# A change to a kernel

A Trainium2 kernel in raw Bass. Each change is traced through the code before it is run; then its result is given, and at the end why.

## The inputs

From the reference program:

~~~python
D_MODEL = 1024
BATCH = 1
SEQ = 256
DEPTH = 2
HEAD_DIM = 64
A_Q_HEADS = 8
A_KV_HEADS = 2
A_GROUP = A_Q_HEADS // A_KV_HEADS
WINDOW = 128
BLOCK = 128
ROPE_THETA = 500000.0
ROPE_DIM = HEAD_DIM // 4
A_WIDTH = A_Q_HEADS * HEAD_DIM
KV_WIDTH = A_KV_HEADS * HEAD_DIM
B_GROUPS = 8
B_GROUP_DIM = 64
B_WIDTH = B_GROUPS * B_GROUP_DIM
CHUNK = 128
EVEN_IN_WIDTH = A_WIDTH + 2 * KV_WIDTH + 2 * B_WIDTH
EVEN_MIX_WIDTH = A_WIDTH + B_WIDTH
POOL_WINDOWS = (2, 4, 8, 16)
POOL_GROUPS = len(POOL_WINDOWS)
POOL_WIDTH = D_MODEL
POOL_GROUP_DIM = POOL_WIDTH // POOL_GROUPS
MEM_LEN = 256
X_HEADS = 4
X_HEAD_DIM = D_MODEL // X_HEADS
N_EXPERTS = 16
N_EXPERT_GROUPS = 4
EXPERTS_PER_GROUP = N_EXPERTS // N_EXPERT_GROUPS
TOP_K = 2
D_EXPERT = D_MODEL // 2
ALPHA = (2.0 * DEPTH) ** 0.25
BETA = (8.0 * DEPTH) ** -0.25
LN_EPS = 1e-5
GRID_W = 64
CTX_LEN = 256
N_MIXERS = 3
Q_BLOCK = 128
ROPE_BASE = 10000.0
NORM_EPS = 1e-6
DIFF_DH = 64
DIFF_HEADS = D_MODEL // (2 * DIFF_DH)
def setup_inputs(seed=0):
    out = dict(first_inputs(seed))
    for name, value in second_inputs(seed + 1).items():
        if name != "x":
            out[name + "_2"] = value
    return out
def setup_inputs(seed=0):
    import zlib
    import numpy as np
    out = dict(_drawn_inputs(seed))
    spreads = {}
    factors = {'l0_sinks': 8.0,
     'l0_sgu_ln_b': 5.392,
     'ada_b_2': 3.25,
     'norm1_g_2': 8.0,
     'norm2_g_2': 6.848,
     'diff_q_norm_2': 8.0,
     'diff_k_norm_2': 8.0,
     'diff_lambda_q1_2': 64.0,
     'diff_lambda_k1_2': 64.0,
     'diff_lambda_q2_2': 8.0,
     'diff_lambda_k2_2': 8.0,
     'diff_subln_2': 8.0,
     'gqa_q_norm_2': 8.0,
     'gqa_k_norm_2': 8.0}
    for name, (base, spread) in spreads.items():
        noise = np.random.default_rng([zlib.crc32(name.encode()), seed]).standard_normal(out[name].shape)
        drawn = base * np.exp(spread * noise) if base else spread * noise
        out[name] = jnp.asarray(drawn.astype(out[name].dtype))
    for name, factor in factors.items():
        out[name] = (out[name] * factor).astype(out[name].dtype)
    return out
~~~

## The kernel

This version passes the check below. Parts that the changes do not touch are left out, as marked.

~~~python
from contextlib import ExitStack
import math
import numpy as np
import concourse.bass as bass
from concourse import mybir
F32 = mybir.dt.float32
F32R = mybir.dt.float32r
I32 = mybir.dt.int32
ACT = mybir.ActivationFunctionType
ALU = mybir.AluOpType
AXX = mybir.AxisListType.X
P = 128
# ... lines 13 to 15 left out
KC = D // P
# ... lines 17 to 24 left out
LAMBDA_INIT = 0.8 - 0.6 * math.exp(0.0)
TWO_PI = 2.0 * math.pi
PI_HI, PI_MID = 6.28125, float(np.float32(0.0019350051879882812))
PI_LO = TWO_PI - PI_HI - PI_MID
# ... lines 29 to 35 stand in the diff
def gated_tiles(n_f):
    return n_f + n_f // 2
TOTAL = (2 * 24
         + 12 + 4 + gated_tiles(F_FFN // P) + 2
# ... lines 40 to 47 left out
MOE_AT.append(MOE_AT[0] + MOE_TILES + 5 + 20)
# ... lines 49 to 53 left out
class Count:
# ... lines 55 to 59 left out
    def get(self, name):
        return self.n.get(name, 0)
    def add(self, name, k=1):
        self.n[name] = self.get(name) + k
    def at(self, name, offset=0):
        value = self.get(name) + offset
        return value if self.i is None else self.i * self.stride[name] + value
    def enter(self, i):
        self.i, self.entered = i, dict(self.n)
    def lo(self, n, moe):
        vector, value = lo_count(n)
        if self.i is not None:
# ... lines 72 to 74 left out
    def leave(self, iterations):
        self.i = None
        for name, stride in self.stride.items():
            gone = self.get(name) - self.entered.get(name, 0)
            assert gone in (0, stride), (name, gone)
# ... lines 80 to 83 left out
def build(nc, A, out):
    ctx = ExitStack()
    with ctx:
        def sb(name, shape, dt=F32):
            return ctx.enter_context(nc.sbuf_tensor(name, shape, dt))
        def sem(name):
            return ctx.enter_context(nc.semaphore(name))
# ... lines 91 to 95 left out
        X = sb("X", [P, NT, D])
# ... lines 97 to 104 left out
        PB = sb("PB", [P, 4, 512])
        PT = sb("PT", [P, 2, 4, TOK])
# ... lines 107 to 111 left out
        modcol = sb("modcol", [P, 2, 96])
        affA = sb("affA", [P, KC])
        bc = sb("bc", [P, B_COLS])
# ... lines 115 to 117 left out
        cond = sb("cond", [P, 2, KC])
# ... lines 119 to 121 left out
        lam = sb("lam", [P, 4])
# ... lines 123 to 133 left out
        raw_landed = [sem(f"raw_landed{i}") for i in range(RAW)]
        hi_done = sem("hi_done")
        lo_done = sem("lo_done")
        lo_done_v = sem("lo_done_v")
        tile_used = sem("tile_used")
        wb_full, wb_freed = sem("wb_full"), sem("wb_freed")
        y_freed = sem("y_freed")
        o_full = sem("o_full")
        t_full, t_freed = sem("t_full"), sem("t_freed")
        src_ready = sem("src_ready")
        hi_evac = sem("hi_evac")
        aff_ready = sem("aff_ready")
        stat_ready = sem("stat_ready")
        stat_done = sem("stat_done")
        max_ready, exp_done, p_ready = sem("max_ready"), sem("exp_done"), sem("p_ready")
# ... lines 149 to 155 stand in the diff
        route_ready = sem("route_ready")
        gathered_sems = ["slots_made",
                         "x_full", "x_hi", "x_ready",
                         "map_full", "map_ready",
# ... lines 160 to 163 left out
                         "y_full", "own"]
        gs = [{name: sem(f"l{layer}_{name}") for name in gathered_sems} for layer in range(2)]
        result_ready = sem("result_ready")
        out_done = sem("out_done")
        PBf = PB[:, :, :].rearrange("p a b -> p (a b)")
# ... lines 169 to 182 left out
        silu_buf = PBf[:, 0:512].rearrange("p (s t) -> p s t", s=2)
        he_buf = PBf[:, 512:1024].rearrange("p (s t) -> p s t", s=2)
# ... lines 185 to 188 left out
        onehot = PBf[:, 0:512].rearrange("p (e t s) -> p e t s", e=2, t=NT)
        hid_f32 = PBf[:, 512:640].rearrange("p (e s) -> p e s", e=2)
        hid_silu = PBf[:, 640:768].rearrange("p (e s) -> p e s", e=2)
        gu_rows = PBf[:, 1024:1536].rearrange("p (e n) -> p e n", e=2)
# ... lines 193 to 195 left out
        def gate_of(cnd, layer, part):
            lo = layer * 6 * D + part * D
            return mods_d[cnd:cnd + 1, lo:lo + D].rearrange("a d -> (a d)").partition_broadcast(P)
# ... lines 199 to 201 left out
        for part in (2, 5):
            prm_loads.append([(0, gate_of(1, 0, part))])
        prm_loads.append([(0, (A["l0_sgu_ln_g"], A["l0_sgu_ln_b"]))])
        for layer in (0, 1):
            for n in (1, 2, 3):
                prm_loads.append([(0, rowb(A[f"l{layer}_ln{n}_g"])), (1, rowb(A[f"l{layer}_ln{n}_b"]))])
        for layer in (0, 1):
            for part in (2, 5):
                prm_loads.append([(0, gate_of(0, layer, part))])
# ... lines 211 to 217 left out
        def _(sp):
            c = Count()
            def load(pieces, moe=False):
# ... lines 221 to 225 left out
                elif n >= RAW:
                    sp.wait_ge(tile_used, n + 1 - RAW)
                for dst, src in pieces(raw[:, slot, :]):
                    sp.dma_start(dst, src).then_inc(raw_landed[slot], 16)
# ... lines 230 to 325 left out
        def _(pool):
            c = Count()
            def lo():
                n = c.get("tile")
                if not by_vector(n):
                    pool.wait_ge(hi_done, c.at("tile", 1 - N_MOD))
                    nc.gpsimd.tensor_tensor(w_lo[:, n % RING, :], raw[:, n % RAW, :],
                                            w_hi[:, n % RING, :].bitcast(F32), ALU.subtract).then_inc(lo_done, 1)
# ... lines 334 to 351 left out
        def _(pe):
# ... lines 353 to 379 left out
            def transpose_src(n=1):
                c.add("src", n)
                pe.wait_ge(src_ready, c.get("src"))
            def to_at(src):
                for t in range(NT):
                    transpose_src()
                    for h in range(2):
                        bank = wb_wait()
                        for j in range(4):
                            k = 4 * h + j
                            ins = pe.transpose(bank[:, j * P:(j + 1) * P], src[:, t, k * P:(k + 1) * P], ident[:, :])
                        ins.then_inc(wb_full, 1)
                at_wait()
# ... lines 393 to 417 left out
            def gated(n_f, moe=False):
# ... lines 419 to 428 left out
                def dn(first, last):
# ... lines 430 to 433 left out
                    for j in range(2):
                        for t in range(NT):
                            s_hi = he_hi[:, f0 + j, t * P:(t + 1) * P]
                            s_lo = he_lo[:, f0 + j, t * P:(t + 1) * P]
                            for n in range(2):
                                at = j * D + n * 512
                                ins = parts(PS[:, 2 * ((pair + n) % 2) + t, :], s_hi, s_lo, hi[:, at:at + 512],
                                            lo[:, at:at + 512], first and j == 0, last and j == 1)
# ... lines 442 to 445 left out
                def step(first=False):
                    gu()
                    gu()
                    dn(first, False)
# ... lines 450 to 458 left out
            def attention(n, s_groups, scores, n_chunks, pv):
# ... lines 460 to 474 left out
                for it in range(n + 3):
                    if it < n:
                        for g in range(s_groups):
                            bank = wb_wait()
                            scores(it, g, bank).then_inc(wb_full, 1)
# ... lines 480 to 487 left out
                return PS[:, 2 * pair, :]
            def to_cols(srcs):
                for at in range(0, len(srcs), 4):
                    bank = wb_wait()
# ... lines 492 to 498 stand in the diff
            def mod_cols(layer):
                pe.wait_ge(mod_in, 32 * (layer + 1))
                bank = wb_wait()
                pe.transpose(bank[:, 0:96], mod_staged[layer], ident[0:96, 0:96]).then_inc(wb_full, 1)
            for j in range(len(mod_groups)):
                bank = wb_wait()
                for h in range(2):
                    n = c.get("tile")
                    pe.wait_ge(raw_landed[n % RAW], 32 * (n // RAW + 1))
                    for kk in range(4):
                        k = 4 * h + kk
                        ins = pe.matmul(bank[0:2, :], cond[:, :, k], raw[:, n % RAW, kk * 512:(kk + 1) * 512],
# ... lines 511 to 514 left out
            def diff(path):
                nk = TOK * (1 + path)
                to_at(H)
# ... lines 518 to 535 left out
                if path:
                    pe.wait_ge(kv_in, 32)
                attention(16, 2, scores, lambda i: nk // P, pv)
                to_at(H)
                gemm(2)
                to_at(H)
                gated(F_FFN // P)
            def gqa_kv_cols(t, first):
                return [H[:, t, first + j * P:first + (j + 1) * P] for j in range(2)]
            diff(0)
            mod_cols(1)
            to_at(H)
# ... lines 548 to 551 left out
            def cross(layer):
                to_at(H)
                gemm_t(4)
                gemm(2)
                to_at(X)
# ... lines 557 to 577 left out
            def moe(layer):
                to_at(X)
# ... lines 580 to 583 left out
                ins.then_inc(wb_full, 1)
                transpose_src()
                bank = wb_wait()
                for t in range(NT):
                    ins = pe.transpose(bank[:, t * N_EXP:(t + 1) * N_EXP], PBf[0:N_EXP, t * P:(t + 1) * P],
                                       ident[0:N_EXP, 0:N_EXP])
                ins.then_inc(wb_full, 1)
# ... lines 591 to 597 left out
                ins.then_inc(wb_full, 1)
# ... lines 599 to 606 left out
            def experts_gathered(layer):
# ... lines 608 to 628 left out
                def gu():
                    n = q.get("gu")
                    hi, lo = tile_wait(True)
                    if n % 4 == 0:
                        value = n // 4 + 1
                        pe.wait_ge(g["x_ready"], value if q.i is None else q.i * 2 + value)
# ... lines 635 to 652 left out
                def down():
# ... lines 654 to 656 left out
                    pe.wait_ge(g["hidden_ready"], value if q.i is None else q.i * 8 + value)
# ... lines 658 to 713 left out
                pe.sem_inc(wb_full, N_EXP // 2)
            def experts_dense():
                for e2 in range(N_EXP // 2):
# ... lines 717 to 722 left out
                    ins.then_inc(wb_full, 1)
                gated(N_EXP * F_EXPERT // P, True)
            for layer in range(2):
                to_at(X)
                if layer == 0:
                    pe.wait_ge(tab_landed, 16 * 5)
# ... lines 729 to 755 left out
                    for t in range(NT):
# ... lines 757 to 761 left out
                        ins.then_inc(wb_full, 1)
# ... lines 763 to 766 left out
                else:
                    gemm(2)
                    transpose_src()
                    pe.wait_ge(tab_landed, 16 * 6)
                    for j2 in range(4):
# ... lines 772 to 776 left out
                        ins.then_inc(wb_full, 1)
# ... lines 778 to 792 left out
            to_at(H)
# ... lines 794 to 817 left out
            to_at(H)
            gated(F_FFN // P)
        @block.scalar
        def _(act):
            c = Count()
            def split():
# ... lines 824 to 826 left out
                act.wait_ge(raw_landed[n % RAW], use if i is None else i * (32 * LOOP_TILES // RAW) + use)
                if n >= N_MOD + RING:
                    used = n - RING + 1
                    act.wait_ge(tile_used, used if i is None else i * LOOP_TILES + used)
# ... lines 831 to 839 left out
            def full():
                ahead()
                c.add("full")
                act.wait_ge(wb_full, c.get("full"))
            def bank():
                b = PS[:, 4 + c.get("wb") % 4, :]
                c.add("wb")
                return b
            def prm():
# ... lines 849 to 852 left out
                for j, src in prm_loads[n]:
                    if isinstance(src, tuple):
                        for m, s in enumerate(src):
                            act.dma_start(PRM[:, 0, m * 512:(m + 1) * 512], rowb(s)).then_inc(prm_landed, 16)
                    else:
                        act.dma_start(PRM[:, j, :], src).then_inc(prm_landed, 16)
                c.add("prm")
            def stat():
                ahead()
                c.add("stat")
                act.wait_ge(stat_ready, c.get("stat"))
            def root(ap):
                stat()
# ... lines 866 to 876 stand in the diff
                            c.add("aff")
                            act.wait_ge(aff_ready, c.get("aff"))
                            hi_of(dst, PBf[:, h * 512:(h + 1) * 512].rearrange("p (k t) -> p k t", k=4))
                        else:
                            full()
                            hi_of(dst, bank().rearrange("p (k t) -> p k t", k=4))
            def plain(n):
                c.add("full", n)
                c.add("wb", n)
            def gated(n_f, moe):
                def gu():
# ... lines 888 to 890 left out
                    nc.scalar.activation(silu_buf[:, f % 2, :], bank()[:, 0:TOK], ACT.Silu).then_inc(silu_done, 1)
                    c.add("tile")
                    c.add("gu")
                    if moe:
                        c.add("he32")
                        v = c.get("he32")
                        act.wait_ge(he_f32, v if c.i is None else c.i * 8 + v)
# ... lines 898 to 909 left out
                with act.Fori(0, loops) as i:
# ... lines 911 to 914 left out
                    assert c.get("split") - before[0] == LOOP_TILES
# ... lines 916 to 921 left out
            def attention(n, s_groups, nk, kind, scale, o_at=None, evac=None, chunks=None):
                def e(i):
# ... lines 924 to 926 left out
                    c.add("full", s_groups)
                    for g in range(s_groups):
# ... lines 929 to 932 left out
                        if kind == "sink":
                            nc.scalar.activation(s[:, 2:3], bc[:, B_SINK + i % 8:B_SINK + i % 8 + 1], ACT.Exp, bias=s[:, 0:1])
                            ins = nc.scalar.activation(p, p, ACT.Exp, bias=s[:, 0:1], accum_out=s[:, 1:2])
                        else:
                            ins = nc.scalar.activation(p, b[:, 0:w], ACT.Exp, bias=s[:, 0:1], scale=scale, accum_out=s[:, 1:2])
                    ins.then_inc(exp_done, 1)
                def copy_t(i):
# ... lines 940 to 944 left out
                    if kind in ("cross", "gqa"):
                        h, t = divmod(i, 2)
                        dst = PT[:, h % 2, 0:k, t * P:(t + 1) * P]
                    else:
                        dst = PT[:, i % 2, 0:k, 0:P]
                    nc.scalar.activation(dst, b[:, 0:k * P].rearrange("p (k q) -> p k q", k=k), ACT.Copy).then_inc(t_freed, 1)
                for it in range(n + 3):
# ... lines 952 to 957 left out
                    if 0 <= it - 3 < n and o_at and o_at(it - 3):
                        c.add("o")
                        act.wait_ge(o_full, c.get("o"))
                        hi_of(*evac(it - 3))
            def experts_gathered(layer):
# ... lines 963 to 982 left out
                def hidden():
# ... lines 984 to 986 left out
                    nc.scalar.activation(hid_silu[:, n % 2, :], PS[:, 4 + n % 2, 2 * P:2 * P + SLOTS], ACT.Silu)\
                        .then_inc(g["hidden_silu"], 1)
                def outputs():
# ... lines 990 to 992 left out
                    nc.scalar.activation(o_parts[0].rearrange("p (m n) -> p m n", m=2), PS[:, 6:8, :], ACT.Identity,
                                         scale=st[:, p, 0:1]).then_inc(g["o_hi"], 1)
                def step(m, first=False, last=False):
                    if m % 2 == 0 and not first:
# ... lines 997 to 1010 left out
                step(0, first=True)
                steps, loops = steps_of(N_EXP * F_EXPERT // P)
                with act.Fori(0, loops) as i:
# ... lines 1014 to 1018 left out
                    assert c.get("split") - before == LOOP_TILES
# ... lines 1020 to 1026 left out
                outputs()
                act.sem_inc(silu_done, N_EXP * F_EXPERT // P)
                act.sem_inc(he_hi_done, N_EXP * F_EXPERT // P)
            def o_bank():
# ... lines 1031 to 1036 stand in the diff
                    nc.scalar.activation(H[:, t, D:2 * D], X[:, t, :], ACT.Square, accum_out=ms[:, t:t + 1]).then_inc(act_step, 1)
                    c.add("own")
                    act.wait_ge(act_step, 1 + c.get("own"))
                    nc.scalar.activation(ms[:, 2 + t:3 + t], ms[:, t:t + 1], ACT.Sqrt, scale=1.0 / D, bias=ms[:, 4:5])\
                        .then_inc(stat_done, 1)
            loads = [(ident[:, :], A["c_ident"]), (colin[C_LAT:C_LAT + 8, :], A["c_2"].rearrange("a (k p) -> (a k) p", p=P)),
# ... lines 1043 to 1047 left out
                     (bc[:, B_SINK:B_SINK + 8], rowb(A["l0_sinks"])),
                     (bc[:, B_RBIAS:B_RBIAS + 16], rowb(A["router_bias"])),
                     (bc[:, B_DQ:B_DQ + 64], rowb(A["diff_q_norm_2"][0])),
                     (bc[:, B_DK:B_DK + 64], rowb(A["diff_k_norm_2"][0])),
                     (bc[:, B_SUB:B_SUB + 128], rowb(A["diff_subln_2"][0])),
                     (bc[:, B_GQ:B_GQ + 128], rowb(A["gqa_q_norm_2"][0])),
                     (bc[:, B_GK:B_GK + 128], rowb(A["gqa_k_norm_2"][0])),
                     (bc[:, B_LAM:B_LAM + 64], rowb(A["diff_lambda_q1_2"][0])),
                     (bc[:, B_LAM + 64:B_LAM + 128], rowb(A["diff_lambda_k1_2"][0])),
                     (bc[:, B_LAM + 128:B_LAM + 192], rowb(A["diff_lambda_q2_2"][0])),
                     (bc[:, B_LAM + 192:B_LAM + 256], rowb(A["diff_lambda_k2_2"][0])),
                     (bc[:, B_INVF:B_INVF + 8], rowb(A["c_invf"])),
                     (rw[:, :, :], A["router_w"].rearrange("(k p) n -> p k n", p=P)),
                     (pos_i[:, :], A["positions"][0].rearrange("(t p) -> p t", p=P))]
            bias = A["ada_b_2"].rearrange("l n -> (l n)")
            for layer, rows in enumerate(mod_rows):
                col0 = layer * 6 * D
# ... lines 1065 to 1080 stand in the diff
                stat()
                col0 = layer * 6 * D
                for buf, at, n in mod_rows[layer]:
                    act.dma_start(mods_d[:, col0:col0 + n], buf[0:2, at:at + n]).then_inc(mod_out, 16)
                    col0 += n
            def mod_from_dram(layer):
                act.wait_ge(mod_out, (32, 80)[layer])
                for cnd in range(2):
                    act.dma_start(mod_staged[layer][48 * cnd:48 * cnd + 48, :], mods_rows[layer, cnd]).then_inc(mod_in, 16)
            tiles(N_MOD // 2)
            mod_to_dram(0)
# ... lines 1092 to 1102 stand in the diff
            def diff(path):
                nk = TOK * (1 + path)
                if path:
                    act.dma_start(KT[:, :, 0:TOK], kd_d).then_inc(kv_in, 16)
                    act.dma_start(V[:, 0:2, :], vd_d).then_inc(kv_in, 16)
# ... lines 1108 to 1114 stand in the diff
                    heads(8)
                tiles(4)
                plain(8)
                if not path:
                    ahead()
                    c.add("stat")
                    act.wait_ge(stat_ready, c.get("stat"))
# ... lines 1122 to 1125 left out
                c.add("o", 4)
                heads(8)
                to_at()
                c.add("y", 2)
# ... lines 1130 to 1143 stand in the diff
            plain(NT)
            ahead()
            c.add("stat")
            act.wait_ge(stat_ready, c.get("stat"))
# ... lines 1148 to 1150 left out
            act.dma_start(X[:, :, :], A["x"][0].rearrange("(t p) d -> p t d", p=P)).then_inc(x_landed, 16)
            act.dma_start(TAB[:, :], A["c_masks"]).then_inc(tab_landed, 16)
            for q in range(4):
                act.dma_start(sgu_raw[:, 2 * q:2 * q + 2, :], A["l0_sgu_w"][2 * q:2 * q + 2].rearrange("g t s -> t g s"))\
                    .then_inc(tab_landed, 16)
            def norm():
                for _ in range(NT):
                    root(mv[:, 0:1])
            for layer in range(2):
                to_at()
                if layer == 0:
                    prm()
                    c.add("y", 4)
                    stat()
                    nc.scalar.activation(trig[:, 2:4, :, :], trig[:, 2:4, :, :], ACT.Sin).then_inc(stat_done, 1)
                    tiles(7)
                    for t in range(NT):
                        stat()
                        nc.scalar.activation(H[:, t, 768:1792], H[:, t, 768:1792], ACT.Gelu_apprx_tanh).then_inc(stat_done, 1)
# ... lines 1170 to 1178 left out
                    for t in range(NT):
                        full()
                        hi_of(at_hi[:, 4:8, t * P:(t + 1) * P], bank().rearrange("p (k q) -> p k q", k=4))
                else:
                    c.add("y", 2)
                    act.dma_start(V[:, 0:2, :], A["c_band"]).then_inc(tab_landed, 16)
                    tiles(4)
                    for j2 in range(4):
                        full()
                        hi_of(at_hi[:, 2 * j2:2 * j2 + 2, :], bank().rearrange("p (k t) -> p k t", k=2))
                    tiles(1)
                    for g in range(4):
# ... lines 1191 to 1194 left out
                        hi_of(at_hi[:, 2 * g:2 * g + 2, :], PBf[:, 0:512].rearrange("p (k t) -> p k t", k=2))
                act.dma_start(H[:, :, 0:D], A["mem"][0].rearrange("(t p) d -> p t d", p=P)).then_inc(x_landed, 16)
# ... lines 1197 to 1199 left out
                to_at()
                norm()
# ... lines 1202 to 1204 left out
                to_at()
# ... lines 1206 to 1212 left out
                norm()
                prm()
                to_at()
                plain(2)
                stat()
                nc.scalar.activation(rt[:, 1, :, :], rt[:, 1, :, :], ACT.Exp).then_inc(stat_done, 1)
# ... lines 1219 to 1232 left out
                assert c.get("split") == split_to
                norm()
            diff(1)
            act.dma_start(KT[:, 0:2, 0:TOK], kg_d).then_inc(kv_in, 16)
            act.dma_start(V[:, 0:2, 0:TOK], vg_d).then_inc(kv_in, 16)
# ... lines 1238 to 1244 stand in the diff
                tiles(2)
                heads((4, 4, 2)[n])
            plain(3 * NT)
            attention(16, 1, lambda i: 512, "gqa", 128 ** -0.5, o_at=lambda i: i % 4 == 3, chunks=lambda i: 4,
                      evac=lambda i: (at_hi[:, 2 * (i // 4):2 * (i // 4) + 2, :], o_bank().rearrange("p (k q) -> p k q", k=2)))
            c.add("y", 2)
# ... lines 1251 to 1257 stand in the diff
        def _(dve):
            c = Count()
            def D1(ins):
                ins.then_inc(dve_step, 1)
                c.add("step")
                dve.wait_ge(dve_step, c.get("step"))
# ... lines 1264 to 1270 left out
            def full():
                c.add("full")
                dve.wait_ge(wb_full, c.get("full"))
            def bank():
                b = PS[:, 4 + c.get("wb") % 4, :]
                c.add("wb")
                return b
# ... lines 1278 to 1280 left out
            def lo_of(dst, src, hi):
                return dve.tensor_tensor(dst, src, hi.bitcast(F32), ALU.subtract)
            def done():
                c.add("done")
                dve.wait_ge(stat_done, c.get("done"))
            def lo_tile(n):
                assert by_vector(n)
                value = n + 1 - N_MOD
                dve.wait_ge(hi_done, value if c.i is None else c.i * LOOP_TILES + value)
# ... lines 1290 to 1295 left out
            def ask(ins):
                ins.then_inc(stat_ready, 1)
                c.add("ask")
                dve.wait_ge(stat_ready, c.get("ask"))
            def ready(ins):
                ins.then_inc(src_ready, 1)
                c.add("src")
                dve.wait_ge(src_ready, c.get("src"))
# ... lines 1304 to 1307 left out
                return PS[:, 2 * (pair % 2) + t, :]
            def to_at(A8=None, B8=None):
                quarters = [(t, h) for t in range(NT) for h in range(2)]
                freed_before = c.get("wb")
# ... lines 1312 to 1321 stand in the diff
                                                    ALU.mult, ALU.add)
                        ins.then_inc(aff_ready, 1)
                        c.add("aff")
                        banks[j] = tmp
                def lo(j):
                    t, h = quarters[j]
                    sl = (slice(None), slice(4 * h, 4 * h + 4), slice(t * P, (t + 1) * P))
                    hi_wait()
                    lo_of(at_lo[sl], banks[j], at_hi[sl]).then_inc(wb_freed, 1)
                    dve.wait_ge(wb_freed, freed_before + j + 1)
                for j in range(len(quarters) + 1):
                    if j < len(quarters):
                        scale(j)
                    if j:
                        lo(j - 1)
# ... lines 1337 to 1340 left out
            def prm_wait():
                n = c.get("prm")
                need = sum(sum(len(s) if isinstance(s, tuple) else 1 for _, s in prm_loads[j]) for j in range(n + 1))
                dve.wait_ge(prm_landed, 16 * need)
                c.add("prm")
            def layer_norm_tiles(signal=True):
                prm_wait()
                for t in range(NT):
                    mean_var(t)
                    D1(dve.tensor_copy(hs[:, 0, 0:1], mv[:, 0:1]))
                    ask(dve.tensor_scalar(mv[:, 0:1], mv[:, 1:2], LN_EPS, None, ALU.add))
                    done()
                    D1(dve.reciprocal(mv[:, 1:2], mv[:, 0:1]))
                    D1(dve.tensor_scalar(X[:, t, :], X[:, t, :], hs[:, 0, 0:1], mv[:, 1:2], ALU.subtract, ALU.mult))
                    D1(dve.tensor_tensor(X[:, t, :], X[:, t, :], PRM[:, 0, :], ALU.mult))
                    (ready if signal else D1)(dve.tensor_tensor(X[:, t, :], X[:, t, :], PRM[:, 1, :], ALU.add))
                if signal:
                    dve.wait_ge(src_ready, c.get("src"))
# ... lines 1359 to 1374 left out
            def residual_gate(per_pair, to_rms=True):
                prm_wait()
                order = [(p, t) for p in range(2) for t in range(NT)] if per_pair else [(p, t) for t in range(NT) for p in range(2)]
                first, gated_by, last_of_pair = c.get("y"), {}, {p: max(j for j, o in enumerate(order) if o[0] == p) for p in range(2)}
                seen = set()
                for j in range(len(order) + 1):
                    if j < len(order):
# ... lines 1382 to 1385 left out
                        ins = dve.tensor_tensor(PBf[:, j * 512:(j + 1) * 512], ybank(first + p, t),
# ... lines 1387 to 1395 left out
                    if j:
# ... lines 1397 to 1399 left out
                        ins = dve.tensor_tensor(x, x, PBf[:, (j - 1) * 512:j * 512], ALU.add)
                        if p == 1 and to_rms:
                            ins.then_inc(stat_ready, 1)
                            c.add("ask")
# ... lines 1404 to 1408 left out
            def rms_to_h(asked=False):
                if not asked:
                    for _ in range(NT):
                        ask(dve.tensor_copy(hs[:, 0, 0:1], hs[:, 0, 0:1]))
# ... lines 1413 to 1416 left out
            def affine_of(cnd, layer, norm):
                first = cnd * 48 + (0 if norm == 0 else 24)
# ... lines 1419 to 1433 left out
            def settled():
                dve.wait_ge(dve_step, c.get("step"))
                dve.wait_ge(stat_ready, c.get("ask"))
# ... lines 1437 to 1471 left out
            def gated(n_f, moe):
                def gu(e):
# ... lines 1474 to 1481 left out
                    if moe:
# ... lines 1483 to 1485 left out
                        dve.wait_ge(he_f32, v if c.i is None else c.i * 8 + v)
# ... lines 1487 to 1511 left out
            def attention(n, s_groups, nk, kind, scale, o_at, o_evac):
                t0 = c.get("t")
                def m(i):
                    w = nk(i)
                    for g in range(s_groups):
                        full()
                        b = bank()
                        s = st[:, (s_groups * i + g) % 8, :]
                        if kind == "sink":
# ... lines 1521 to 1527 left out
                            D1(dve.tensor_reduce(s[:, 3:4], p, AXX, ALU.max))
                            ins = dve.tensor_scalar(s[:, 0:1], s[:, 3:4], bc[:, B_SINK + h:B_SINK + h + 1], -1.0, ALU.max, ALU.mult)
                        else:
                            D1(dve.tensor_reduce(s[:, 3:4], b[:, 0:w], AXX, ALU.max))
                            ins = dve.tensor_scalar(s[:, 0:1], s[:, 3:4], -scale, None, ALU.mult)
                    ins.then_inc(max_ready, 1)
                def norm(i):
# ... lines 1535 to 1537 left out
                    if kind == "diff":
# ... lines 1539 to 1544 left out
                        D1(dve.tensor_scalar(p1, p1, s1[:, 2:3], lam[:, 2:3], ALU.mult, ALU.mult))
# ... lines 1546 to 1558 left out
                for it in range(n + 3):
                    if it < n:
                        m(it)
                    if 0 <= it - 1 < n:
                        norm(it - 1)
# ... lines 1564 to 1571 left out
            for small in (hs[:, :, :], mv[:, :], lam[:, :]):
                D1(dve.memset(small, 0.0))
            D1(dve.memset(ms[:, 4:5], RMS_EPS))
            dve.wait_ge(setup_landed, 16 * N_SETUP)
            full()
            hi_wait()
            D1(lo_of(rw_lo[:, :, :], rw[:, :, :], rw_hi[:, :, :]))
            dve.wait_ge(act_step, 1)
            freed(dve.tensor_copy(col[:, :], bank()[:, 0:C_ROWS]))
            def mod_cols(layer):
# ... lines 1582 to 1587 stand in the diff
                if j % 12 == 11:
                    ask(dve.tensor_copy(hs[:, 0, 0:1], hs[:, 0, 0:1]))
# ... lines 1590 to 1606 stand in the diff
                if path:
                    rms_to_h()
                to_at(a, b8)
                if path:
                    dve.wait_ge(tab_landed, 16 * 7)
                for n in range(4):
                    y_to([H[:, t, n * 512:(n + 1) * 512] for t in range(NT)])
                    settled()
                    head_norm(8, 64, n * 512, (B_DQ, B_DK)[n // 2], signal=n == 3 and not path)
                    if path:
                        axial(8, 64, n * 512, signal=n == 3)
                for n in range(2):
                    y_to([V[:, 2 * path + u, n * 512:(n + 1) * 512] for u in range(NT)])
                settled()
                for t in range(NT):
                    for j in range(4):
                        if j < 2:
                            cols_out(QT[:, 4 * j:4 * j + 4, t * P:(t + 1) * P])
                        else:
                            k0 = path * TOK + t * P
                            cols_out(KT[:, 4 * j - 8:4 * j - 4, k0:k0 + P])
                dve.wait_ge(wb_freed, c.get("wb"))
                if not path:
                    ask(dve.tensor_copy(hs[:, 0, 0:1], hs[:, 0, 0:1]))
# ... lines 1631 to 1637 left out
                head_norm(8, P, 0, B_SUB, signal=True)
                to_at()
                residual_gate(2)
                a, b8 = affine_of(1 - path, 0, 1)
                rms_to_h(asked=True)
                to_at(a, b8)
# ... lines 1644 to 1649 left out
            to_at(a, b8)
# ... lines 1651 to 1666 left out
            ask(dve.tensor_copy(hs[:, 0, 0:1], hs[:, 0, 0:1]))
            def cross(layer):
                dve.wait_ge(x_landed, 16 * (3 + layer))
# ... lines 1670 to 1672 left out
                to_at()
# ... lines 1674 to 1679 left out
                to_at()
# ... lines 1681 to 1742 left out
            def experts_gathered(layer):
# ... lines 1744 to 1747 left out
                own = dict(n=0)
                def chain(ins):
                    own["n"] += 1
                    ins.then_inc(g["own"], 1)
                    dve.wait_ge(g["own"], own["n"] if q.i is None else q.i * own["stride"] + own["n"])
# ... lines 1753 to 1779 left out
                def outputs():
# ... lines 1781 to 1783 left out
                    dve.scalar_tensor_tensor(o_parts[1].rearrange("p (m n) -> p m n", m=2), PS[:, 6:8, :], st[:, p, 0:1],
                                             o_parts[0].bitcast(F32).rearrange("p (m n) -> p m n", m=2),
                                             ALU.mult, ALU.subtract).then_inc(g["o_ready"], 1)
# ... lines 1787 to 1847 left out
            for layer in range(2):
                if layer == 0:
                    dve.wait_ge(x_landed, 32)
# ... lines 1851 to 1853 left out
                if layer == 0:
# ... lines 1855 to 1870 left out
                    dve.wait_ge(tab_landed, 16 * 5)
# ... lines 1872 to 1958 left out
            dve.wait_ge(tab_landed, 16 * 8)
# ... lines 1960 to 2004 left out
def constants():
# ... lines 2006 to 2008 left out
    own = np.where(i[None, :] <= i[:, None], 0.0, -1e30)
# ... lines 2010 to 2040 left out
~~~

## The check

Each version is built for the chip and then run in the instruction-level simulator with its race detector on. The run must end, and the outputs must be finite and agree with the reference within bounds. A version can fail by a data race, a semaphore race, a deadlock, NaN or inf, wrong values, a read of memory that it has not written, or a refusal by the build. The simulator fills memory that was never written with NaN and refuses most reads of bytes that still belong to an earlier tile.

## Change 1, to the kernel above

~~~diff
--- before.py
+++ after.py
@@ -29,7 +29,8 @@
 ROUND = 12582912.0
 C_LAT, C_CTX, C_N1, C_N2, C_POOL, C_SGUB, C_ROWS = 0, 8, 16, 32, 48, 56, 64
 B_SINK, B_RBIAS, B_DQ, B_DK, B_SUB, B_GQ, B_GK, B_LAM, B_INVF, B_COLS = 0, 8, 24, 88, 152, 280, 408, 536, 792, 800
-N_SETUP = 26
+N_COLIN = 7
+N_SETUP = 19
 SLOTS = 64
 T_IOTA, T_FOLD, T_COLS = 384, 448, 512
 PAIR = dict(made=2, slots=2, gu=8, hidden=8, down=4, spread=2)
@@ -149,7 +150,8 @@
         silu_done, he_f32, he_hi_done, he_ready = sem("silu_done"), sem("he_f32"), sem("he_hi_done"), sem("he_ready")
         dve_step = sem("dve_step")
         act_step = sem("act_step")
-        setup_landed, x_landed, tab_landed, prm_landed = sem("setup_landed"), sem("x_landed"), sem("tab_landed"), sem("prm_landed")
+        colin_landed, setup_landed, x_landed, tab_landed, prm_landed = \
+            sem("colin_landed"), sem("setup_landed"), sem("x_landed"), sem("tab_landed"), sem("prm_landed")
         prm_used = sem("prm_used")
         mod_out, mod_in = sem("mod_out"), sem("mod_in")
         kv_out, kv_in = sem("kv_out"), sem("kv_in")
@@ -492,7 +494,7 @@
                     for j, s in enumerate(srcs[at:at + 4]):
                         ins = pe.transpose(bank[:, j * P:(j + 1) * P], s, ident[:, :])
                     ins.then_inc(wb_full, 1)
-            pe.wait_ge(setup_landed, 16 * N_SETUP)
+            pe.wait_ge(colin_landed, 16 * N_COLIN)
             bank = wb_wait()
             pe.transpose(bank[:, 0:C_ROWS], colin[0:C_ROWS, :], ident[0:C_ROWS, 0:C_ROWS]).then_inc(wb_full, 1)
             pe.wait_ge(act_step, 1)
@@ -866,11 +868,22 @@
                 nc.scalar.activation(ap, ap, ACT.Sqrt).then_inc(stat_done, 1)
             def hi_of(dst, src):
                 nc.scalar.activation(dst, src, ACT.Copy).then_inc(hi_evac, 1)
-            def to_at(affine=False):
+            def to_at(affine=None):
                 for t in range(NT):
                     for h in range(2):
                         dst = at_hi[:, 4 * h:4 * h + 4, t * P:(t + 1) * P]
-                        if affine:
+                        if affine is not None and h:
+                            full()
+                            b = bank().rearrange("p (k t) -> p k t", k=4)
+                            tmp = PBf[:, 512:1024].rearrange("p (k t) -> p k t", k=4)
+                            for k in range(4):
+                                ins = nc.scalar.activation(tmp[:, k, :], b[:, k, :], ACT.Identity, scale=affA[:, 4 + k:5 + k],
+                                                           bias=affine[:, 4 + k:5 + k])
+                            ins.then_inc(act_step, 1)
+                            c.add("own")
+                            act.wait_ge(act_step, 1 + c.get("own"))
+                            hi_of(dst, tmp)
+                        elif affine is not None:
                             ahead()
                             bank()
                             c.add("full")
@@ -1031,6 +1044,9 @@
                 b = PS[:, 2 * (c.get("y") % 2), :]
                 c.add("y")
                 return b
+            def shifts(cnd, layer, norm):
+                first = cnd * 48 + 24 * norm
+                return modcol[:, layer, first:first + 8]
             def rms():
                 for t in range(NT):
                     stat()
@@ -1065,16 +1081,18 @@
                 for buf, at, n in rows:
                     loads.append((buf[0:2, at:at + n], bias[col0:col0 + n].partition_broadcast(2)))
                     col0 += n
-            assert len(loads) == N_SETUP
-            for dst, src in loads:
+            assert len(loads) == N_COLIN + N_SETUP
+            for dst, src in loads[:N_COLIN]:
+                act.dma_start(dst, src, allow_slow_non_contiguous=True).then_inc(colin_landed, 16)
+            c.add("full")
+            act.wait_ge(wb_full, 1)
+            b = bank()
+            nc.scalar.activation(cond[:, :, :], b[:, 0:16].rearrange("p (c k) -> p c k", c=2), ACT.Silu).then_inc(act_step, 1)
+            for dst, src in loads[N_COLIN:]:
                 act.dma_start(dst, src, allow_slow_non_contiguous=True).then_inc(setup_landed, 16)
             act.dma_start(X[:, :, :], A["ctx_2"][0].rearrange("(t p) d -> p t d", p=P)).then_inc(x_landed, 16)
             act.wait_ge(setup_landed, 16 * N_SETUP)
             nc.scalar.activation(rw_hi[:, :, :], rw[:, :, :], ACT.Copy).then_inc(hi_evac, 1)
-            c.add("full")
-            act.wait_ge(wb_full, 1)
-            b = bank()
-            nc.scalar.activation(cond[:, :, :], b[:, 0:16].rearrange("p (c k) -> p c k", c=2), ACT.Silu).then_inc(act_step, 1)
             c.add("split", N_MOD)
             c.add("wb", 24)
             def mod_to_dram(layer):
@@ -1092,11 +1110,11 @@
             mod_from_dram(0)
             tiles(4)
             rms()
+            stat()
+            nc.scalar.activation(lam[:, 0:2], lam[:, 0:2], ACT.Exp).then_inc(stat_done, 1)
             tiles(N_MOD // 2 - 4)
             mod_to_dram(1)
             plain(1)
-            stat()
-            nc.scalar.activation(lam[:, 0:2], lam[:, 0:2], ACT.Exp).then_inc(stat_done, 1)
             mod_from_dram(1)
             def heads(n):
                 root(hs[:, 1, 0:NT * n])
@@ -1108,7 +1126,7 @@
                     act.dma_start(TAB[:, 0:256].rearrange("p (t c) -> p t c", t=NT),
                                   A["c_ax64"].rearrange("(t p) c -> p t c", p=P)).then_inc(tab_landed, 16)
                     rms()
-                to_at(True)
+                to_at(shifts(1 - path, 0, 0))
                 prm()
                 for _ in range(4):
                     tiles(2)
@@ -1130,14 +1148,14 @@
                 tiles(4)
                 rms()
                 prm()
-                to_at(True)
+                to_at(shifts(1 - path, 0, 1))
                 c.add("y", 2)
                 gated(F_FFN // P, False)
             c.add("y", 6)
             diff(0)
             plain(1)
             rms()
-            to_at(True)
+            to_at(shifts(1, 1, 0))
             c.add("y", 1)
             tiles(2)
             heads(2)
@@ -1238,7 +1256,7 @@
             act.dma_start(TAB[:, :].rearrange("p (t c) -> p t c", t=NT),
                           A["c_ax128"].rearrange("(t p) c -> p t c", p=P)).then_inc(tab_landed, 16)
             rms()
-            to_at(True)
+            to_at(shifts(0, 1, 0))
             c.add("y", 3)
             prm()
             for n in range(3):
@@ -1251,7 +1269,7 @@
             tiles(4)
             rms()
             prm()
-            to_at(True)
+            to_at(shifts(0, 1, 1))
             c.add("y", 2)
             gated(F_FFN // P, False)
         @block.vector
@@ -1312,10 +1330,15 @@
                 banks = []
                 def scale(j):
                     h = quarters[j][1]
+                    tmp = PBf[:, h * 512:(h + 1) * 512].rearrange("p (k t) -> p k t", k=4)
+                    if A8 is not None and h == 1:
+                        c.add("full")
+                        bank()
+                        banks.append(tmp)
+                        return
                     full()
                     banks.append(bank().rearrange("p (k t) -> p k t", k=4))
                     if A8 is not None:
-                        tmp = PBf[:, j % 2 * 512:(j % 2 + 1) * 512].rearrange("p (k t) -> p k t", k=4)
                         for i in range(4):
                             k = 4 * h + i
                             ins = dve.tensor_scalar(tmp[:, i, :], banks[j][:, i, :], A8[:, k:k + 1], B8[:, k:k + 1],
@@ -1582,6 +1605,16 @@
                 full()
                 freed(dve.tensor_copy(modcol[:, layer, :], bank()[:, 0:96]))
                 dve.wait_ge(wb_freed, c.get("wb"))
+            def lambda_column():
+                for j in range(2):
+                    l0 = B_LAM + 128 * j
+                    D1(dve.tensor_tensor(bc[:, l0:l0 + 64], bc[:, l0:l0 + 64], bc[:, l0 + 64:l0 + 128], ALU.mult))
+                    D1(dve.tensor_reduce(lam[:, j:j + 1], bc[:, l0:l0 + 64], AXX, ALU.add))
+                ask(dve.tensor_scalar(lam[:, 3:4], lam[:, 0:1], 1.0, None, ALU.mult))
+                done()
+                D1(dve.tensor_tensor(lam[:, 2:3], lam[:, 1:2], lam[:, 0:1], ALU.subtract))
+                D1(dve.tensor_scalar(lam[:, 2:3], lam[:, 2:3], -LAMBDA_INIT, None, ALU.add))
+                D1(dve.tensor_scalar(bc[:, B_SUB:B_SUB + 128], bc[:, B_SUB:B_SUB + 128], 1.0 - LAMBDA_INIT, None, ALU.mult))
             for j, group in enumerate(mod_groups):
                 tiles(2)
                 freed(dve.tensor_tensor(group, group, bank()[0:2, :], ALU.add))
@@ -1590,17 +1623,9 @@
                 if j == 13:
                     dve.wait_ge(x_landed, 16)
                     rms_to_h()
+                    lambda_column()
                 if j == MOD_COLS_AT:
                     mod_cols(0)
-            for j in range(2):
-                l0 = B_LAM + 128 * j
-                D1(dve.tensor_tensor(bc[:, l0:l0 + 64], bc[:, l0:l0 + 64], bc[:, l0 + 64:l0 + 128], ALU.mult))
-                D1(dve.tensor_reduce(lam[:, j:j + 1], bc[:, l0:l0 + 64], AXX, ALU.add))
-            ask(dve.tensor_scalar(lam[:, 3:4], lam[:, 0:1], 1.0, None, ALU.mult))
-            done()
-            D1(dve.tensor_tensor(lam[:, 2:3], lam[:, 1:2], lam[:, 0:1], ALU.subtract))
-            D1(dve.tensor_scalar(lam[:, 2:3], lam[:, 2:3], -LAMBDA_INIT, None, ALU.add))
-            D1(dve.tensor_scalar(bc[:, B_SUB:B_SUB + 128], bc[:, B_SUB:B_SUB + 128], 1.0 - LAMBDA_INIT, None, ALU.mult))
             def diff(path):
                 nk = TOK * (1 + path)
                 a, b8 = affine_of(1 - path, 0, 0)
~~~

### Trace

1. Hunks in order.
 - Constants: `N_COLIN = 7`, `N_SETUP` 26 to 19.
 - Semaphores: `colin_landed` is added.
 - PE start: the first wait moves to `colin_landed` at 112.
 - ACT `to_at`: for h=1 with an affine, ACT writes `PBf[:, 512:1024]` from the PSUM bank, using `affA` and `modcol`, then signals `act_step` and copies to `at_hi`.
 - `shifts` is added and returns a `modcol` slice.
 - ACT set-up: seven loads, then the `cond` Silu, then 19 loads.
 - ACT lambda Exp: moves from after `mod_to_dram(1)` to directly after the first `rms()`.
 - ACT callers: six `to_at(True)` become `to_at(shifts(...))`.
 - DVE `scale(j)`: for h=1 it only counts and names `tmp`; `tmp` is now indexed by h instead of j % 2.
 - DVE lambda block: becomes `lambda_column()`, called at j == 13.

2. Do the load counts agree? `loads` begins with `ident` and the `C_LAT` rows. Lines 1043 to 1047 are left out, and the row constants name five more column groups (CTX, N1, N2, POOL, SGUB), which suits seven. After them come 12 `bc` loads, `rw` and `pos_i`, making 14. The `mod_rows` pieces number five, because `mod_from_dram` waits for 32 and then 80, that is 2 and 3 DMAs. 14 + 5 = 19, and 7 + 19 = 26. The waits of 112 and 304 equal the full increments.

3. Can the split set-up deadlock or read early? PE needs only `ident` and `colin` for its first transpose, behind `wait_ge(colin_landed, 112)`. ACT waits `wb_full` 1, runs Silu and then issues the other loads. PE does not wait on `setup_landed` there, so no cycle forms. DVE still has `dve.wait_ge(setup_landed, 16 * N_SETUP)` before its `rw`, `bc` and bias reads, and ACT still waits before `rw_hi`. DVE reads the first bank after `act_step` 1, which follows the Silu read of that bank. That keeps the two engines apart on the bank, as the Trainium skill's PSUM page demands.

4. Do the `act_step` values still match? Silu gives 1. Each Square in `rms` adds one and waits `1 + c.get("own")`. The new branch adds one with the same counter, twice per affine `to_at`. All increments come from ACT, whose queue is FIFO, and PE and DVE wait only for the first. Closed. The new semaphore wait also orders the ACT write of `tmp` before `hi_of(dst, tmp)` reads it.

5. Does the lambda move keep the stat order? DVE asks at j = 11, twice in `rms_to_h` at j = 13, once in `lambda_column`, and then at j = 23. ACT takes `mod_to_dram(0)`, `rms` (two), Exp, and `mod_to_dram(1)`. The orders agree. `bc` has landed, `lam` was zeroed, and `done()` precedes the subtraction. Closed.

6. Are the affine operands right for ACT? `affine=` is `modcol[:, layer, first:first+8]` with first = 48·cnd + 24·norm, the same `first` as the one printed in `affine_of`. The rest of `affine_of` is left out, so B8 being that slice is not shown. The operands are per-partition [P,1] scale and bias, and ScalarE can read PSUM. In each quarter pair ACT first waits for `aff_ready` from the DVE scale of h=0. DVE issues that after `affine_of`, so `affA` precedes the ACT read.

7. Counts inside affine `to_at`: the quarters are j=0 (0,0), j=1 (0,1), j=2 (1,0), j=3 (1,1). `aff_ready` rises only for j=0 and 2, and ACT adds `aff` only for those. Each quarter still adds one `full`, one `wb` and one `hi_evac`. Does DVE read a missing tile in `lo(1)`? It does `hi_wait()` first. The `hi_evac` of quarter 1 follows the write of `tmp` on ACT, so the read after write is ordered. The bank of j=1 is freed by `lo(1)` after ACT read it. Closed.

8. Who protects `PBf[:, 512:1024]` from reuse? It is written by ACT at j=1 and again at j=3, and DVE reads it in `lo(1)` and `lo(3)`. The DVE loop, by hand:
 - iteration 0: `scale(0)`, which increments `aff_ready`.
 - iteration 1: `scale(1)` (count only), `lo(0)`.
 - iteration 2: `scale(2)`, which increments `aff_ready`, then `lo(1)`.
 - iteration 3: `scale(3)` (count only), `lo(2)`.
 - iteration 4: `lo(3)`.

 ACT, by hand: j=0 waits `aff_ready` and copies. j=1 waits `wb_full`, writes `tmp`, waits `act_step` and copies. j=2 waits the second `aff_ready` and copies `PBf[:, 0:512]`. j=3 waits `wb_full` and writes `PBf[:, 512:1024]` again.

 The only DVE event ACT needs before j=3 is the `aff_ready` of `scale(2)`, and DVE issues that before `lo(1)`. So `lo(1)`, `lo_of(at_lo[sl], banks[1], at_hi[sl])`, which reads `tmp`, is not ordered by it.

9. Could another wait close this? `full()` at j=3 waits for the PE transpose of quarter 3. The body of `wb_wait` is left out. The banks are `PS[:, 4 + c.get("wb") % 4, :]`, a ring of four, so quarter 3 needs the bank used by the quarter before this call's first one, and its reuse does not require `lo(1)`. The source tiles of `H` are signalled by `rms_to_h`, wholly before DVE enters `to_at`. `ahead()` inside `full()` has its body left out; the printed split waits name `raw_landed` and `tile_used`, driven by DMA and PE. The new `act_step` wait is ACT's own. `wb_freed` from `lo(1)` is waited by DVE, and no printed ACT line waits it.

10. Was this closed before? The old writer of that half at j=3 was DVE's own `scale(3)`, issued after `lo(1)` and after `dve.wait_ge(wb_freed, freed_before + j + 1)`. The change moves the write to ACT and leaves that guard on DVE. The half at 0:512 stays safe: `scale(2)` on DVE follows `lo(0)` and its wait.

11. Is the first ACT write, at j=1, safe against older uses? After `residual_gate` the DVE reads of `PBf` precede the signals that lead to `rms`, `H` and the PE transposes, so `full()` covers them. Only the second write inside one call is open.

12. Forecast: the set-up split, the lambda move and the semaphore counts close. The fault is the write after read on `PBf[:, 512:1024]`: ACT's four Identity activations of j=3 against DVE's `lo(1)`. It occurs in every affine `to_at`, first in `diff(0)`. The dependency is absent on every schedule, so a race detector should report it before any value comparison. The remaining doubt is an ordering hidden in the left-out `wb_wait` or `ahead`. The expected failure is a data race in SBUF.

Verdict before the run: it fails with a data race (chance of passing: 9 in 100).

### Result

The version failed with a data race.

~~~text
RaceCondition: Single-core race (core 0)
WRITE(PB) without proper synchronization with prior op READ(PB) which is DVE instruction #59, but this WRITE is only synchronized with DVE instructions through #58.
Prior Instruction I-15609 : DVE TensorTensor wait:S[hi_evac]>=3 out=[dt.float32r@at_lo_set+1024:[[2048, 128], [256, 4], [1, 128]]] in=[dt.float32@PB_set+512:[[2048, 128], [1, 512]], dt.float32@at_hi_set+1024:[[2048, 128], [256, 4], [1, 128]]] op=AluOpType.subtract  update:S[wb_freed]++1
Current Instruction I-12993 : ACT Activation wait:S[wb_full]>=6 out=[dt.float32@PB_set+512:[[2048, 128], [1, 128]]] in=[dt.float32@PS_set+2560:[[4096, 128], [1, 128]], dt.float32@modcol_set+52:[[192, 128], [1, 1]], dt.float32@affA_set+4:[[8, 128], [1, 1]], 0] func=ActivationFunctionType.Identity 
~~~

## Trying a fix

Steps 8 to 10 found this. The prior READ is `lo(1)` on PB_set+512 (wait hi_evac>=3, DVE #59). The WRITE is quarter 3's first ACT Identity (wb_full>=6), covered only through #58, the last `tensor_scalar` of `scale(2)`. A repair must put `lo(1)` before that `aff_ready`.

~~~diff
--- before.py
+++ after.py
@@ -1354,7 +1354,9 @@
                     dve.wait_ge(wb_freed, freed_before + j + 1)
                 for j in range(len(quarters) + 1):
+                    if j and A8 is not None:
+                        lo(j - 1)
                     if j < len(quarters):
                         scale(j)
-                    if j:
+                    if j and A8 is None:
                         lo(j - 1)
             def mean_var(t):
~~~

With an affine, DVE now finishes `lo(1)`, including its `wb_freed` wait, before `scale(2)` raises the `aff_ready` that ACT awaits ahead of quarter 3. No deadlock follows: quarter 1's `hi_evac` needs only `aff_ready` of quarter 0 and the PE transpose. Counts and the plain path are unchanged. The remaining risk is a fault hidden behind this one: the B8 slice, an older reader of PB, or values in a later call. Chance of passing: 85 in 100.

The patched version passed the check.

The run confirms that finishing `lo(1)` before `scale(2)` raises `aff_ready` removes the race, and that no second fault showed behind it; the patched version was not run on a chip. The patch cures the fault with `PB` and all counts unchanged. It gives up the overlap of `scale(2)`, and of ACT's quarter 2 copy behind it, with `lo(1)`. `scale(2)` also no longer overlaps ACT's work on quarter 1, whose `hi_evac` `lo(1)` awaits. That is more order than the hazard needs, which asks only that `lo(1)` come before ACT's write at j=3. The sentence "A repair must put `lo(1)` before that `aff_ready`" is therefore too strong: a wait on ACT before quarter 3 for the `wb_freed` of `lo(1)`, or separate scratch for quarter 3, would also remove the race. The argument against a deadlock leaves aside ACT's `ahead()`, whose body is left out; the pass settles that for the simulator. The other swapped turns move no instruction, since `scale(1)` and `scale(3)` only count.

## Why change 1 failed

The deciding rule, from the code and the message: a write on one engine must be ordered, by a wait or a chain of waits, after every earlier read of the same bytes on another engine. Before the change, DVE's own `wb_freed` wait and its program order gave that; neither binds ACT.

A chip is exposed too: the Trainium skill's architecture page calls the engines independent and unsynchronized access to the same memory a real hazard. If ACT overtakes, the low part of t=0's h=1 quarter can be computed from t=1's values.

The trace in hindsight. The forecast was right, and by the real cause. Steps 8 and 10 decided it, and both hold.

One false count, in step 1: "six `to_at(True)` become `to_at(shifts(...))`". The diff changes five calls: two in `diff`, then `shifts(1, 1, 0)`, `shifts(0, 1, 0)` and `shifts(0, 1, 1)`.

Step 2 rests partly on left-out load lines, step 6 on left-out parts of `affine_of`, step 9 on `wb_wait` and `ahead`, and step 11 on left-out parts of `residual_gate`. The result settles step 9's doubt: the message shows ACT ordered only through DVE #58. The pass of the patched version supports the load split, the lambda move and the affine operands in the simulator.

To carry over. When one engine's scratch write moves to another engine, list each earlier reader of that scratch on another engine and find a wait on the new writer that reaches it, directly or through a chain. Program order and semaphore waits on the old engine cover the new writer only where it waits for a signal issued after them.
